# A change to a kernel

A Trainium2 kernel in raw Bass. Each change is traced through the code before it is run; then its result is given, and at the end why.

## The inputs

From the reference program:

~~~python
D_MODEL = 2048
BATCH = 1
SEQ = 256
DEPTH = 2
BLOCK_Q = 128
RMS_EPS = 1e-6
ROPE_THETA = 10000.0
MASK_VALUE = -1e30
DA_HEADS = 8
DA_QK_DIM = 128
DA_V_DIM = 2 * DA_QK_DIM
DA_WIDTH = DA_HEADS * DA_V_DIM
LAMBDA_STD = 0.1
SB_HEADS = 16
SB_HEAD_DIM = 128
SB_WIDTH = SB_HEADS * SB_HEAD_DIM
SEGMENT_SIZES = (
    2 * DA_HEADS * DA_QK_DIM,
    2 * DA_HEADS * DA_QK_DIM,
    DA_WIDTH,
    DA_WIDTH,
    SB_WIDTH,
    SB_WIDTH,
    SB_WIDTH,
    SB_WIDTH,
    D_MODEL,
    D_MODEL,
)
IN_COLS = sum(SEGMENT_SIZES)
N_META = 16
D_MIX = D_MODEL
CONV_W = D_MIX // 4
CONV_K = 31
HEAD_DIM = 64
N_HEADS = (D_MIX // 2) // HEAD_DIM
N_KV = 4
GROUP = N_HEADS // N_KV
ATT_W = N_HEADS * HEAD_DIM
KV_W = N_KV * HEAD_DIM
WINDOW = 128
BLOCK = 128
ROT_DIM = HEAD_DIM // 4
ROPE_THETA_2 = 500000.0
LRU_W = D_MIX // 4
LRU_HEADS = 8
LRU_HEAD_DIM = LRU_W // LRU_HEADS
LRU_CONV_K = 4
LRU_C = 8.0
IN_TOTAL = sum(IN_WIDTHS)
OUT_IN = CONV_W + ATT_W + LRU_W
LN_EPS = 1e-5
def setup_inputs(seed=0):
    out = dict(first_inputs(seed))
    for name, value in second_inputs(seed + 1).items():
        if name != "x":
            out[name + "_2"] = value
    return out
def setup_inputs(seed=0):
    import zlib
    import numpy as np
    out = dict(_drawn_inputs(seed))
    spreads = {}
    factors = {'norm_gain': 3.489,
     'qk_q_gain': 8.0,
     'qk_k_gain': 8.0,
     'lambda_k2': 7.725,
     'subln_gain': 8.0,
     'ln_in_g_2': 2.858,
     'conv_dw_b_2': 8.0,
     'conv_ln_g_2': 52.799,
     'conv_ln_b_2': 51.985,
     'conv_pw_b_2': 38.121,
     'attn_sinks_2': 45.672,
     'lru_conv_b_2': 8.0,
     'lru_ba_2': 200.0,
     'lru_bx_2': 64.0,
     'ln_in_b_2': 4.047}
    for name, (base, spread) in spreads.items():
        noise = np.random.default_rng([zlib.crc32(name.encode()), seed]).standard_normal(out[name].shape)
        drawn = base * np.exp(spread * noise) if base else spread * noise
        out[name] = __import__('jax').numpy.asarray(drawn.astype(out[name].dtype))
    for name, factor in factors.items():
        out[name] = (out[name] * factor).astype(out[name].dtype)
    return out
~~~

## The kernel

This version passes the check below. Parts that the changes do not touch are left out, as marked.

~~~python
from contextlib import ExitStack
import itertools
import math
import numpy as np
import concourse.bass as bass
from concourse import mybir
F32 = mybir.dt.float32
F32R = mybir.dt.float32r
ACT = mybir.ActivationFunctionType
ALU = mybir.AluOpType
AX = mybir.AxisListType
P = 128
DEPTH = 2
D = 2048
SEQ = 256
KC = D // P
NT = SEQ // P
HALF = 1024
RING = 4
# ... lines 20 to 33 left out
META = 16
TOK = META + SEQ
# ... lines 36 to 38 left out
ALPHA = (2.0 * DEPTH) ** 0.25
LRU_C = 8.0
UNITS2 = 14
U2 = DEPTH * UNITS1
HALVES2 = HALVES * UNITS2
KEY, VAL, QUERY, CVAL, CGLU, RX, RGATE, AGATE, CGATE = 0, 2, 4, 12, 16, 20, 24, 28, 36
IN_TILES = [0, 1, 2, 3,  4, 12, 16, 5,  13, 17, 6, 14,  18, 7, 15, 19,  20, 8, 21, 22,
            9, 23, 24, 25,  10, 11, 26, 27,  28, 29, 30, 31,  32, 33, 34, 35,  36, 37, 38, 39]
MADE = [IN_TILES.index(i) + 1 for i in range(40)]
Y_HI = list(range(QUERY, QUERY + 8)) + list(range(RX, RX + 4)) + list(range(CVAL, CVAL + 4))
Y_LO = list(range(AGATE, AGATE + 8)) + list(range(RGATE, RGATE + 4)) + list(range(CGATE, CGATE + 4))
ATT_START, ATT_STEP = 16, 7
FROM = [0] * (DEPTH - 1) + [META]
PAIR = [i + 8 if i < 8 else i - 8 if i < 16 else i for i in range(32)]
E_ID = 0
E_COS = P
E_SIN = E_COS + TOK
E_MASK = E_SIN + TOK
SMETA, S1, S0, S_COLS = 0, META, META + TOK, META + TOK + META + P
E_COLS = E_MASK + S_COLS
R2_DW = 0
R2_DWB = R2_DW + 4 * CONV_K
R2_LNG, R2_LNB, R2_PWB = R2_DWB + 4, R2_DWB + 8, R2_DWB + 12
R2_LRUW = R2_PWB + 4
R2_LRUB = R2_LRUW + 4 * LRU_K
R2_BA, R2_BX, R2_LAM = R2_LRUB + 4, R2_LRUB + 8, R2_LRUB + 12
R2_POSTG = R2_LAM + 4
R2_POSTB = R2_POSTG + KC
R2_SINK = R2_POSTB + KC
# ... lines 68 to 73 stand in the diff
        k, s = n % HALVES2 // HALVES, n % HALVES
        if (s == 7) if k == 0 else (s >= 4) if k == 10 else s % 2:
            tiles += 4 if k == 0 else 1
            table.append((None, tiles))
        else:
            free[s % RING] += 1
            table.append((s % RING, free[s % RING]))
    return table
RELEASED = releases()
SQ_MADE = [2, 2, 5, 5, 8, 8, 11, 11, 3, 6, 9, 12, 13, 14, 15, 16]
class Memory:
    def __init__(self, nc, ctx):
        self.nc, self.ctx = nc, ctx
        self.at = 16512
    def place(self, name, shape, dt=F32, at=None):
        size = -(-4 * int(np.prod(shape[1:])) // 64) * 64
        offset = self.at if at is None else at
        if at is None:
            self.at += size
        return self.nc.alloc_sbuf_tensor_at(name, list(shape), dt, offset=offset)
    def psum(self, name, shape):
        return self.ctx.enter_context(self.nc.psum_tensor(name, list(shape), F32))
    def sem(self, name):
        return self.ctx.enter_context(self.nc.semaphore(name))
    def sems(self, name, n):
        return [self.sem(f"{name}{i}") for i in range(n)]
def build_program(nc, weights, x_in, consts1, params1, kept1, rope1, meta_in, ln_in, consts2, params2,
                  mats2, out):
    with ExitStack() as ctx:
        mem = Memory(nc, ctx)
        sem, sems = mem.sem, mem.sems
# ... lines 105 to 107 left out
        acc = mem.psum("acc", [P, 4, 512])
        work = mem.psum("work", [P, 4, 512])
        raw_loaded = sems("raw_loaded", RING)
        hi_ready = sem("hi_ready")
        split_ready = sem("split_ready")
        split_free = sems("split_free", RING)
        acc_ready = sem("acc_ready")
# ... lines 115 to 123 left out
        kept = mem.place("kept", [P, DEPTH, KC + 2])
# ... lines 125 to 154 left out
        set_loaded, cst_loaded, par_loaded = sem("set_loaded"), sem("cst_loaded"), sem("par_loaded")
        const_set, scale_due = sem("const_set"), sem("scale_due")
        tables_ready, lam_dots, lam_exps, lam_ready = sem("tables_ready"), sem("lam_dots"), sem("lam_exps"), sem("lam_ready")
        x_ss, x_rstd = sem("x_ss"), sem("x_rstd")
        hT_turned, hT_hi, hT_lo = sem("hT_turned"), sem("hT_hi"), sem("hT_lo")
        qk_evac, qk_sq, qk_sum, rotating, qk_rs, qn_ready = (
            sem(n) for n in ("qk_evac", "qk_sq", "qk_sum", "rotating", "qk_rs", "qn_ready"))
        qkT_turned, qkT_copied, scored = sem("qkT_turned"), sem("qkT_copied"), sem("scored")
        maxed, probs, mixing, mixed, aT_turned, aT_copied = (
            sem(n) for n in ("maxed", "probs", "mixing", "mixed", "aT_turned", "aT_copied"))
        sp_steps, sp_ln, sp_sum, sp_ready, cumulated, w_arg, w_ready = (
            sem(n) for n in ("sp_steps", "sp_ln", "sp_sum", "sp_ready", "cumulated", "w_arg", "w_ready"))
        av_ready, o_sq, head_steps, o_rs, u_ready = (sem(n) for n in ("av_ready", "o_sq", "head_steps", "o_rs", "u_ready"))
        uT_turned, uT_hi, uT_lo = sem("uT_turned"), sem("uT_hi"), sem("uT_lo")
        vz_evac, z_tanh, z_half, z_ready = (sem(n) for n in ("vz_evac", "z_tanh", "z_half", "z_ready"))
        gate_tanh, gate_ready, ya_ready, yb_ready, y_ready = (
            sem(n) for n in ("gate_tanh", "gate_ready", "ya_ready", "yb_ready", "y_ready"))
        yT_turned, yT_hi, yT_lo, x_added = sem("yT_turned"), sem("yT_hi"), sem("yT_lo"), sem("x_added")
        mem.at = stack_base + 4 * NT * D
        F = mem.place("F", [P, KC, TOK])
        h2 = [mem.place(f"h2_{s}", [P, KC, TOK], F32R) for s in ("hi", "lo")]
# ... lines 176 to 181 left out
        cst2 = mem.place("cst2", [P, E_COLS])
        mat2 = mem.place("mat2", [P, M_COLS])
        par2 = mem.place("par2", [P, R2_COLS])
# ... lines 185 to 189 left out
        rs2 = mem.place("rs2", [P, TOK])
# ... lines 191 to 193 left out
        ones_d = mem.place("ones_d", [P, P])
# ... lines 195 to 200 left out
        Qc = mem.place("Qc", [P, TOK])
        fsum = mem.place("fsum", [P, TOK])
# ... lines 203 to 206 left out
        sp_t = [small2[:, 16 + 4 * i:20 + 4 * i] for i in range(6)]
        neg_sink = small2[:, 40:56]
        neg_spl = sp_t[0]
        hb_ln = small2[:, 100:104]
        neg_m2, sum2, rec2, dsink, esink = (small2[:, 56 + 6 * i:62 + 6 * i] for i in range(5))
        mean_in, ss_in, var_in, rstd_in = (small2[:, 88 + 3 * i:91 + 3 * i] for i in range(4))
        junk_in = [mem.place(f"junk_in{n}", [P, D], at=stack_base + 4 * NT * D + 3 * 4 * KC * TOK + 4 * D * n) for n in range(3)]
        out_rows = mem.place("out_rows", [P, NT, D], at=stack_base + 4 * NT * D + 3 * 4 * KC * TOK)
        in_sum, in_center, in_ss, in_var = (sem("in_sum"), sem("in_center"), sem("in_ss"), sem("in_var"))
        in_rstd, in_ready, turned2, f_ready = (sem("in_rstd"), sem("in_ready"), sem("turned2"), sem("f_ready"))
        f_hi, f_lo, par2_loaded, in2_loaded = (sem("f_hi"), sem("f_lo"), sem("par2_loaded"), sem("in2_loaded"))
        set2, prep, prep_exp, tile_ready = (sem("set2"), sem("prep"), sem("prep_exp"), sem("tile_ready"))
        tile_copied, tile_added, v2_turned, k2_ready = (sem("tile_copied"), sem("tile_added"), sem("v2_turned"), sem("k2_ready"))
        v2_copied, q_cos, q_ready = sem("v2_copied"), sem("q_cos"), sem("q_ready")
        scored2, attending, a_exp, normed, p_turned = (
            sem("scored2"), sem("attending"), sem("a_exp"), sem("normed"), sem("p_turned"))
        pt_copied, o_ready, o_copied = (sem("pt_copied"), sem("o_ready"), sem("o_copied"))
        glu_ready, conv_done, rconv, gate_ready2 = (sem("glu_ready"), sem("conv_done"), sem("rconv"), sem("gate_ready2"))
        gate_min, gate_tanh2, r_parts, r_gate, r_i, r_decay, r_tanh, r_square, r_rest, r_root = (
            sem(n) for n in ("gate_min", "gate_tanh2", "r_parts", "r_gate", "r_i", "r_decay", "r_tanh", "r_square", "r_rest", "r_root"))
        lru_u, lru_h, lru_y = sem("lru_u"), sem("lru_h"), sem("lru_y")
        silu_tanh, silu_ready, attn_out = sem("silu_tanh"), sem("silu_ready"), sem("attn_out")
        ln_sums, ln_center, ln_sq, ln_var, ln_scaled, ln_half, ln_tanh, ln_out = (
            sem(n) for n in ("ln_sums", "ln_center", "ln_sq", "ln_var", "ln_scaled", "ln_half", "ln_tanh", "ln_out"))
        pw_ready, pw_gated, y2_hi, y2_lo = sem("pw_ready"), sem("pw_gated"), sem("y2_hi"), sem("y2_lo")
        post_fsum, post_mean, post_shift, post_center, post_alpha, post_sq = (
# ... lines 233 to 238 stand in the diff
            x, o = PJ[:, CVAL + ch, :], PJ[:, CGLU + ch, :]
            w = R2_DW + CONV_K * ch + CONV_K - 1 - j
            k = max(j, FROM[l])
            if j == 0:
                return eng.tensor_scalar(o[:, k:TOK], x[:, k:TOK], par2[:, w:w + 1], par2[:, R2_DWB + ch:R2_DWB + ch + 1],
                                         ALU.mult, ALU.add)
            return eng.scalar_tensor_tensor(o[:, k:TOK], x[:, k - j:TOK - j], par2[:, w:w + 1], o[:, k:TOK], ALU.mult, ALU.add)
        R_M, R_T, CO, RG = PJ[:, 0:4, :], PJ[:, RX:RX + 4, :], PJ[:, CGLU:CGLU + 4, :], PJ[:, RGATE:RGATE + 4, :]
        AG = [PJ[:, AGATE + 4 * a:AGATE + 4 * a + 4, :] for a in range(2)]
        CG = PJ[:, CGATE:CGATE + 4, :]
        def of_tokens(l, i):
            return FROM[l] if QUERY <= i < QUERY + 8 or i >= RGATE else 0
        def score_parts(l):
            return ((S1, S0), (S0, S_COLS)) + (() if FROM[l] else ((SMETA, S1),))
        def masking(l, c):
            parts = len(score_parts(l))
            each = [1, parts, 1, 1, 1, 1]
            count = sum(8 * (len(score_parts(m)) + 5) for m in range(l)) + sum(each) * c
            return list(itertools.accumulate(each, initial=count))[1:]
        def exps_made(l, c):
            return sum(8 * (2 * len(score_parts(m)) + 1) for m in range(l)) + (2 * len(score_parts(l)) + 1) * (c + 1)
        def scaled(l, c):
            return sum(16 * len(score_parts(m)) for m in range(l)) + 2 * len(score_parts(l)) * (c + 1)
        block = ctx.enter_context(nc.Block())
        n_halves = weights.shape[0]
        def kind_of(l, i, kind):
# ... lines 265 to 278 left out
        def _(sp):
# ... lines 280 to 302 left out
        def _(pool):
# ... lines 304 to 375 left out
            for l in range(DEPTH):
# ... lines 377 to 383 left out
            pool.wait_ge(x_added, 4 * DEPTH)
            pool.dma_start(cst2[:, :], consts2).then_inc(in2_loaded, 16)
# ... lines 386 to 388 left out
            pool.memset(ones_d[:, :], 1.0 / D).then_inc(set2, 1)
# ... lines 390 to 398 left out
            def prepare(l):
                pool.wait_ge(f_lo, KC * (l + 1))
                pool.dma_start(par2[:, :], params2[bass.ds(l, 1), :, :].rearrange("a p n -> p (a n)")).then_inc(par2_loaded, 16)
# ... lines 402 to 408 left out
                lam = par2[:, R2_LAM:R2_LAM + 4]
                e, z, zz, poly, big = sp_t[1:6]
                chain(scale(hb, par2[:, R2_BA:R2_BA + 8], 0.5, None, ALU.mult))
                chain(scale(neg_sink, par2[:, R2_SINK:R2_SINK + 16], -1.0, None, ALU.mult))
                chain(scale(hb_ln, par2[:, R2_LNB:R2_LNB + 4], 0.5, None, ALU.mult))
# ... lines 414 to 433 left out
            def cos_part(l, c):
                pool.wait_ge(tile_copied, 40 * l + MADE[QUERY + c])
                pool.wait_ge(q_ready, 3 * (8 * l + c))
                k = FROM[l]
                pool.tensor_tensor(Qc[:, k:TOK], PJ[:, QUERY + c, k:TOK], cst2[:, E_COS + k:E_COS + TOK], ALU.mult).then_inc(q_cos, 1)
            for l in range(DEPTH):
# ... lines 440 to 443 left out
        def _(act):
# ... lines 445 to 455 left out
            def split2(n):
                use, slot = HALVES * U2 + n, n % RING
                act.wait_ge(raw_loaded[slot], 16 * (use // RING + 1))
                if n >= RING:
                    of, count = RELEASED[n - RING]
                    act.wait_ge(tile_ready if of is None else split_free[of], count)
# ... lines 462 to 484 left out
            def first_step(m):
# ... lines 486 to 489 left out
                for t in range(NT):
                    act.activation(rows[:, t, :], X[:, t, :], ACT.Square, accum_out=ssx[:, t:t + 1]).then_inc(x_ss, 1)
# ... lines 492 to 498 left out
            def evac_vz(m):
                u = first_unit(m, None) + 1
                act.wait_ge(acc_ready, u + 1)
                for t in range(NT):
                    ins = act.activation(VZ[:, t, :, :].rearrange("p a n -> p (a n)"), acc[:, 2 + t, :], ACT.Copy,
# ... lines 504 to 507 left out
            def evac_qk(m):
                u = first_unit(m, None)
                act.wait_ge(acc_ready, u + 1)
                for t in range(NT):
                    ins = act.activation(QK[:, t, :, :].rearrange("p a n -> p (a n)"), acc[:, t, :], ACT.Copy,
# ... lines 513 to 521 left out
            def softmax(m):
                act.wait_ge(maxed, 2 * (m["k"] + 1))
                for a in range(2):
                    for t, (lo, hi) in enumerate(((0, 256), (256, 384))):
                        c = 2 * t + a
                        act.activation(SM[:, a, lo:hi], SM[:, a, lo:hi], ACT.Exp, bias=neg_max[:, c:c + 1],
                                       accum_out=psums[:, c:c + 1]).then_inc(probs, 1)
            def softplus(m):
# ... lines 530 to 535 left out
                act.activation(SM[:, :, :], SM[:, :, :], ACT.Ln, bias=1.0).then_inc(sp_ln, 1)
# ... lines 537 to 539 left out
            def square_o(m):
                act.wait_ge(av_ready, m["n"] + 1)
                for t in range(NT):
                    act.activation(SM[:, t, 0:256], work[:, 1, 256 * t:256 * t + 256], ACT.Square,
# ... lines 544 to 574 left out
            def evac_gate(l, j, b):
                act.wait_ge(acc_ready, UNITS1 * l + 2 * HEADS + 4 * j + b + 1)
                act.wait_ge((ya_ready, yb_ready)[b], 4 * l + j)
                for t in range(NT):
                    ins = act.activation(gate[b][:, t, :], acc[:, 2 * b + t, :], ACT.Tanh, scale=half_rstdx[:, t:t + 1])
# ... lines 580 to 591 left out
            for l in range(DEPTH):
# ... lines 593 to 610 left out
                for n in range(3):
                    for f in (2 * n, 2 * n + 1):
                        split(g0 + 16 + n, 13 + f % 2, 14 + f % 2)
                        if l + 1 < DEPTH:
                            h_hi(l + 1, f)
                    split(g0 + 16 + n, 15, 21 if n < 2 else 16)
            def square_in(n, src, rows_n):
                act.wait_ge(in_center, n + 1)
                act.activation(junk_in[n][0:rows_n, :], src, ACT.Square, accum_out=ss_in[0:rows_n, n:n + 1]).then_inc(in_ss, 1)
# ... lines 620 to 624 left out
            for c in range(KC):
                act.wait_ge(f_ready, c + 1)
                act.activation(h2[0][:, c, :], F[:, c, :], ACT.Copy).then_inc(f_hi, 1)
                if c in (4, 6, 8, 10):
                    split2(RING + (c - 4) // 2)
            def copy_tile(l, t):
# ... lines 631 to 633 left out
                src = work[:, t, k:TOK] if t < 4 else acc[:, (t - 4) % 3, k:TOK]
# ... lines 635 to 640 left out
            def exps(l, c):
                act.wait_ge(attending, masking(l, c)[2])
                for q, (lo, hi) in enumerate(score_parts(l)):
                    for a in range(2):
                        x, i = SS[:, a, lo:hi], 2 * q + a
                        act.activation(x, x, ACT.Exp, bias=neg_m2[:, i:i + 1], accum_out=sum2[:, i:i + 1]).then_inc(a_exp, 1)
# ... lines 647 to 654 left out
            def copy_pt(l, c):
                act.wait_ge(p_turned, 8 * l + c + 1)
                act.activation(PT[:, :, :], work[:, 1:3, 0:384], ACT.Copy).then_inc(pt_copied, 1)
                for a in range(2):
                    act.activation(PTm[:, a, FROM[l]:TOK], work[:, 3 * a, FROM[l]:TOK], ACT.Copy).then_inc(pt_copied, 1)
            def copy_o(l, c):
                act.wait_ge(o_ready, 8 * l + c + 1)
                act.activation(PJ[:, QUERY + c, FROM[l]:TOK], work[:, 0, FROM[l]:TOK], ACT.Copy).then_inc(o_copied, 1)
            def lru_gate(l, n):
# ... lines 664 to 668 left out
                act.activation(dst, acc[:, 3, 0:TOK], ACT.Tanh, scale=0.5, bias=hb[:, 4 * b + j:4 * b + j + 1])\
                    .then_inc(gate_tanh2, 1)
            def silu(l, n, x, last):
                act.wait_ge(tile_copied, 40 * l + MADE[last])
                act.wait_ge(silu_ready, 4 * l + n)
                act.activation(TT[:, :, FROM[l]:TOK], x[:, :, FROM[l]:TOK], ACT.Tanh).then_inc(silu_tanh, 1)
            def square(l, T):
                act.wait_ge(tile_added, KC * l + T + 1)
                act.activation(sqf[:, T, FROM[l]:TOK], F[:, T, FROM[l]:TOK], ACT.Square).then_inc(post_sq, 1)
            def after(l, g):
                k = FROM[l]
# ... lines 680 to 720 left out
                if g == 66:
                    act.activation(CV[:, :, :], R_T, ACT.Square).then_inc(r_square, 1)
# ... lines 723 to 730 left out
                if g == 74:
                    act.wait_ge(ln_center, l + 1)
                    act.activation(LNT[:, :, k:TOK], CO[:, :, k:TOK], ACT.Square).then_inc(ln_sq, 1)
                if g == 76:
                    silu(l, 2, AG[1], AGATE + 7)
                if g == 77:
                    act.wait_ge(ln_var, l + 1)
                    act.activation(rs2[:, k:TOK], rs2[:, k:TOK], ACT.Sqrt).then_inc(norm_root, 1)
# ... lines 739 to 741 left out
                if g == 79:
                    act.wait_ge(ln_scaled, 4 * (l + 1))
                    for a in range(4):
                        act.activation(PJ[:, CGLU + a, k:TOK], PJ[:, CGLU + a, k:TOK], ACT.Identity, scale=0.5,
                                       bias=hb_ln[:, a:a + 1]).then_inc(ln_half, 1)
# ... lines 747 to 753 left out
                    silu(l, 3, CG, CGATE + 3)
                if g in (85, 86):
                    a = 2 * (g - 85)
                    act.wait_ge(pw_gated, 4 * l + a + 2)
                    act.activation(PJr[:, CVAL + a:CVAL + a + 2, k:TOK], PJ[:, CGATE + a:CGATE + a + 2, k:TOK], ACT.Copy).then_inc(y2_hi, 1)
                if g in (104, 106, 108, 110):
                    p = (g - 104) // 2
                    act.wait_ge(post_center, 4 * l + p + 1)
                    act.activation(sqf[:, 2 * p:2 * p + 2, k:TOK], F[:, 2 * p:2 * p + 2, k:TOK], ACT.Square).then_inc(post_sq, 2)
                    square(l, 8 + p)
            def copy_out(q):
                act.wait_ge(turned2, KC + 2 * q + 1)
                act.activation(out_rows[:, 0, 512 * q:512 * q + 512], acc[:, 2 * q % 4, :], ACT.Copy).then_inc(out_copied, 1)
            for l in range(DEPTH):
                last = l == DEPTH - 1
                for g in range(HALVES, HALVES2):
                    split2(HALVES2 * l + g)
                    after(l, g)
                n = HALVES2 * (l + 1)
                if not last:
                    split2(n)
                square(l, 12)
                square(l, 13)
                if not last:
                    split2(n + 1)
                    split2(n + 2)
                square(l, 14)
# ... lines 781 to 793 stand in the diff
                                       bias=par2[:, R2_POSTB + c:R2_POSTB + c + 1]).then_inc(f_ready, 1)
                    if not last:
                        act.wait_ge(f_ready, KC * (l + 1) + 2 * p + 2)
                        act.activation(h2[0][:, 2 * p:2 * p + 2, :], F[:, 2 * p:2 * p + 2, :], ACT.Copy).then_inc(f_hi, 2)
                        if 2 <= p < 6:
                            split2(n + 2 + p)
                    elif p % 2:
                        copy_out(p // 2)
        @block.vector
        def _(dve):
            def split(u, a, b):
                for s in range(a, b):
                    use = HALVES * u + s
                    dve.wait_ge(hi_ready, use + 1)
                    dve.tensor_tensor(w_lo[:, s % RING, :], raw[:, s % RING, :], w_hi[:, s % RING, :], ALU.subtract)\
                        .then_inc(split_ready, 1)
            def h_lo(l, f):
                dve.wait_ge(hT_hi, 8 * l + f + 1)
                for c in (2 * f, 2 * f + 1):
                    ins = dve.scalar_tensor_tensor(
                        hT[1][:, c, :], work[:, f % 4, c % 2 * SEQ:(c % 2 + 1) * SEQ],
                        kept[:, l, c:c + 1], hT[0][:, c, :], ALU.mult, ALU.subtract)
                ins.then_inc(hT_lo, 1)
            def layer_start(l):
                u = UNITS1 * l
                if l == 0:
# ... lines 820 to 828 left out
            def first_step(m):
# ... lines 830 to 842 left out
                dve.tensor_scalar(neg_lam, lam_exp[:, 1:2], lam_exp[:, 0:1], kept[:, l, KC:KC + 1],
                                  ALU.subtract, ALU.subtract).then_inc(lam_ready, 1)
# ... lines 845 to 857 left out
            def mix_maps(m):
                k = m["k"]
                dve.wait_ge(probs, 4 * (k + 1))
                dve.reciprocal(precip, psums).then_inc(mixing, 1)
# ... lines 862 to 897 left out
            def u_lo(m):
# ... lines 899 to 901 left out
                dve.tensor_tensor(lo[:, c, :], work[:, 0, :].rearrange("p (c n) -> p c n", c=2), hi[:, c, :], ALU.subtract)\
# ... lines 903 to 923 left out
            def branch(l, j, b):
# ... lines 925 to 927 left out
                if b == 0:
                    dve.tensor_tensor(y, acc[:, 0:2, :], gate[0][:, :, :], ALU.mult).then_inc(ya_ready, 1)
                else:
                    dve.tensor_tensor(yB[:, :, :], acc[:, 2:4, :], gate[1][:, :, :], ALU.mult).then_inc(yb_ready, 1)
# ... lines 932 to 934 left out
            def y_lo(l, f):
                dve.wait_ge(yT_hi, 8 * l + f + 1)
                dve.tensor_tensor(uaT[1][:, 2 * f:2 * f + 2, :], work[:, f % 4, :].rearrange("p (c n) -> p c n", c=2),
                                  uaT[0][:, 2 * f:2 * f + 2, :], ALU.subtract).then_inc(yT_lo, 1)
            def add_x(l, n):
# ... lines 940 to 942 left out
                dve.tensor_tensor(x, acc[:, 2 * b:2 * b + 2, :], x, ALU.add).then_inc(x_added, 1)
# ... lines 944 to 950 left out
            for l in range(DEPTH):
# ... lines 952 to 970 left out
                for n in range(3):
                    add_x(l, n)
                    split(g0 + 16 + n, 12, 13)
                    for f in (2 * n, 2 * n + 1):
                        split(g0 + 16 + n, 13 + f % 2, 14 + f % 2)
                        if l + 1 < DEPTH:
                            h_lo(l + 1, f)
                    split(g0 + 16 + n, 15, 20 if n < 2 else 16)
                if l + 1 < DEPTH:
                    split(g0 + 20, 0, 3)
                add_x(l, 3)
            dve.wait_ge(x_added, 4 * DEPTH)
# ... lines 983 to 988 left out
            for n, (src, r) in enumerate(groups):
# ... lines 990 to 992 left out
                dve.tensor_scalar(src, src, mean_in[0:r, n:n + 1], None, ALU.subtract).then_inc(in_center, 1)
# ... lines 994 to 1001 left out
            for c in range(KC):
                dve.wait_ge(turned2, c + 1)
                dve.tensor_scalar(F[:, c, :], acc[:, c % 4, 0:TOK], gin[:, c:c + 1], gin[:, KC + c:KC + c + 1],
                                  ALU.mult, ALU.add).then_inc(f_ready, 1)
                if c:
                    dve.wait_ge(f_hi, c)
                    dve.tensor_tensor(h2[1][:, c - 1, :], F[:, c - 1, :], h2[0][:, c - 1, :], ALU.subtract).then_inc(f_lo, 1)
                if c in (4, 6, 8, 10):
                    split2(RING + (c - 4) // 2)
            dve.wait_ge(f_hi, KC)
            dve.tensor_tensor(h2[1][:, KC - 1, :], F[:, KC - 1, :], h2[0][:, KC - 1, :], ALU.subtract).then_inc(f_lo, 1)
            def keys(l):
                dve.wait_ge(tile_copied, 40 * l + MADE[KEY + 1])
                x = PJ[:, KEY:KEY + 2, :]
                cos, sin = (cst2[:, e:e + TOK].unsqueeze(1).to_broadcast([P, 2, TOK]) for e in (E_COS, E_SIN))
# ... lines 1017 to 1022 left out
            def query(l, c):
# ... lines 1024 to 1027 left out
                k = FROM[l]
                dve.stream_shuffle(Qr[:, k:TOK], PJ[:, QUERY + c, k:TOK], PAIR).then_inc(q_ready, 1)
                dve.wait_ge(q_ready, 3 * n - 2)
                dve.tensor_tensor(Qr[:, k:TOK], Qr[:, k:TOK], cst2[:, E_SIN + k:E_SIN + TOK], ALU.mult).then_inc(q_ready, 1)
                dve.wait_ge(q_ready, 3 * n - 1)
                dve.wait_ge(q_cos, n)
                dve.tensor_tensor(Qr[:, k:TOK], Qr[:, k:TOK], Qc[:, k:TOK], ALU.add).then_inc(q_ready, 1)
            def mask_scores(l, c):
# ... lines 1036 to 1040 left out
                mask = cst2[:, E_MASK + first:E_MASK + S_COLS].unsqueeze(1).to_broadcast([P, 2, S_COLS - first])
# ... lines 1042 to 1052 left out
                dve.tensor_tensor(d3, m3, sink, ALU.subtract).then_inc(attending, 1)
            def sum_exps(l, c):
# ... lines 1055 to 1059 left out
                dve.reciprocal(rec2[:, 0:q], sum2[:, 0:q]).then_inc(attending, 1)
# ... lines 1061 to 1072 left out
            def short_conv(l, ch):
                x = PJ[:, RX + ch, :]
                for j in range(LRU_K):
                    w = par2[:, R2_LRUW + LRU_K * ch + LRU_K - 1 - j:R2_LRUW + LRU_K * ch + LRU_K - j]
# ... lines 1077 to 1080 left out
                    else:
                        dve.wait_ge(tile_copied, 40 * l + MADE[RX + ch])
                        dve.tensor_scalar(RC[:, ch, :], x, w, par2[:, R2_LRUB + ch:R2_LRUB + ch + 1], ALU.mult, ALU.add)\
                            .then_inc(rconv, 1)
            def lru_min(l, j):
                dve.wait_ge(gate_ready2, 8 * l + 2 * j + 1)
                dve.tensor_scalar(PJ[:, j, :], acc[:, 3, 0:TOK], par2[:, R2_BA + j:R2_BA + j + 1], 0.0, ALU.add, ALU.min)\
                    .then_inc(gate_min, 1)
            def silu(l, n, x):
                dve.wait_ge(silu_tanh, 4 * l + n + 1)
                x = x[:, :, FROM[l]:TOK]
                dve.scalar_tensor_tensor(x, TT[:, :, FROM[l]:TOK], 1.0, x, ALU.add, ALU.mult).then_inc(silu_ready, 1)
            def attention_out(l, a):
                dve.wait_ge(o_copied, 8 * l + 4 * (a + 1))
                dve.wait_ge(silu_ready, 4 * l + 2 + a)
                x = AG[a][:, :, FROM[l]:TOK]
                dve.tensor_tensor(x, x, PJ[:, QUERY + 4 * a:QUERY + 4 * a + 4, FROM[l]:TOK], ALU.mult).then_inc(attn_out, 1)
            def lo_part(l, n, hi, y, width=4):
                dve.wait_ge(y2_hi, 5 * l + n)
                k = FROM[l]
                x = PJr[:, y:y + width, k:TOK]
                dve.tensor_tensor(x, PJ[:, y:y + width, k:TOK], PJr[:, hi:hi + width, k:TOK], ALU.subtract).then_inc(y2_lo, 1)
            def after(l, g):
                k = FROM[l]
# ... lines 1105 to 1149 left out
                if g == 73:
                    dve.wait_ge(ln_sums, 2 * l + 1)
                    m = acc[:, 3, k:TOK].unsqueeze(1).to_broadcast([P, 4, TOK - k])
# ... lines 1153 to 1155 left out
                if g == 76:
                    dve.wait_ge(ln_sums, 2 * (l + 1))
                    dve.tensor_scalar(rs2[:, k:TOK], acc[:, 3, k:TOK], 4.0, LN_EPS, ALU.mult, ALU.add).then_inc(ln_var, 1)
# ... lines 1159 to 1163 left out
                if g == 78:
                    dve.wait_ge(norm_root, 2 * l + 1)
                    dve.reciprocal(rs2[:, k:TOK], rs2[:, k:TOK]).then_inc(norm_rs, 1)
                    dve.wait_ge(norm_rs, 2 * l + 1)
                    for a in range(4):
                        co = PJ[:, CGLU + a, k:TOK]
                        dve.scalar_tensor_tensor(co, co, par2[:, R2_LNG + a:R2_LNG + a + 1], rs2[:, k:TOK], ALU.mult, ALU.mult)\
# ... lines 1171 to 1179 left out
                if g == 84:
                    silu(l, 3, CG)
                    dve.wait_ge(silu_ready, 4 * (l + 1))
                    for j in range(4):
                        dve.wait_ge(pw_ready, 4 * l + j + 1)
                        x = PJ[:, CGATE + j, k:TOK]
                        dve.scalar_tensor_tensor(x, work[:, j, k:TOK], par2[:, R2_PWB + j:R2_PWB + j + 1], x, ALU.add, ALU.mult)\
# ... lines 1187 to 1194 left out
                if g == 101:
                    dve.wait_ge(post_mean, l + 1)
                    dve.tensor_scalar(Qc[:, k:TOK], work[:, 0, k:TOK], 2.0, None, ALU.mult).then_inc(post_shift, 1)
                    dve.wait_ge(post_shift, 2 * l + 1)
                    alpha_tile(l, 8)
                if g in (102, 104, 106, 108):
                    p = (g - 102) // 2
                    f = F[:, 2 * p:2 * p + 2, k:TOK]
                    dve.tensor_tensor(f, f, Qc[:, k:TOK].unsqueeze(1).to_broadcast([P, 2, TOK - k]), ALU.subtract)\
# ... lines 1204 to 1209 left out
                    alpha_tile(l, 14)
                    alpha_tile(l, 15)
            def alpha_tile(l, T):
                k = FROM[l]
                dve.scalar_tensor_tensor(F[:, T, k:TOK], F[:, T, k:TOK], ALPHA, Qc[:, k:TOK], ALU.mult, ALU.subtract)\
                    .then_inc(post_alpha, 1)
            def add_tile(l, T):
                dve.wait_ge(tile_ready, 56 * l + 40 + T + 1)
                k = FROM[l]
                f, a = F[:, T, k:TOK], acc[:, T % 4, k:TOK]
                if T < 8:
                    dve.scalar_tensor_tensor(f, f, ALPHA, a, ALU.mult, ALU.add).then_inc(tile_added, 1)
                else:
                    dve.wait_ge(post_alpha, 8 * l + T - 7)
                    dve.tensor_tensor(f, f, a, ALU.add).then_inc(tile_added, 1)
                if T % 8 == 0 or T == 15:
                    return
                dve.wait_ge(tile_added, KC * l + T + 1)
                at = 13 * l + (T - 1 if T < 8 else T - 2)
                dve.wait_ge(post_fsum, at)
                before = F[:, T - 1, k:TOK] if T % 8 == 1 else fsum[:, k:TOK]
                dve.tensor_tensor(fsum[:, k:TOK], before, f, ALU.add).then_inc(post_fsum, 1)
            def subtract(l, p, token):
                f = F[:, 2 * p:2 * p + 2, token:TOK]
                d = Qc[:, token:TOK].unsqueeze(1).to_broadcast([P, 2, TOK - token])
                dve.tensor_tensor(f, f, d, ALU.subtract).then_inc(post_sub, 1)
# ... lines 1236 to 1243 stand in the diff
                dve.tensor_tensor(h2[1][:, c, :], F[:, c, :], h2[0][:, c, :], ALU.subtract).then_inc(f_lo, 2)
            def copy_out(q):
                dve.wait_ge(turned2, KC + 2 * q + 2)
                dve.tensor_copy(out_rows[:, 1, 512 * q:512 * q + 512], acc[:, (2 * q + 1) % 4, :]).then_inc(out_copied2, 1)
            for l in range(DEPTH):
                last = l == DEPTH - 1
                for g in range(HALVES, HALVES2):
                    split2(HALVES2 * l + g)
                    after(l, g)
                n = HALVES2 * (l + 1)
                if not last:
                    split2(n)
                    split2(n + 1)
                add_tile(l, 14)
                if not last:
                    split2(n + 2)
                add_tile(l, 15)
                token = FROM[l]
# ... lines 1262 to 1284 stand in the diff
                        copy_out(p // 2 - 2)
                if not last:
                    low(l, KC // 2 - 1)
            copy_out(2)
            copy_out(3)
        @block.tensor
        def _(pe):
            def product(u, stat, s, b):
                pe.wait_ge(split_ready, HALVES * u + s + 1)
                for kk in range(2):
                    kc = 2 * s + kk
                    for t in range(NT):
                        token = slice(t * P, t * P + P)
                        hi, lo = (w[:, s % RING, 512 * kk:512 * kk + 512] for w in (w_hi, w_lo))
                        o = acc[:, 2 * b + t, :]
                        pe.matmul(o, stat[0][:, kc, token], hi, start=(kc == 0), stop=False)
                        pe.matmul(o, stat[0][:, kc, token], lo, start=False, stop=False)
                        ins = pe.matmul(o, stat[1][:, kc, token], hi, start=False, stop=(kc == KC - 1))
                ins.then_inc(acc_ready if s == HALVES - 1 else split_free[s % RING], 1)
            def halves(u, stat, a, b, parts=None):
                for s in range(a, b):
                    if parts is not None:
                        sem_, before = parts
                        pe.wait_ge(sem_, before + s + 1)
                    product(u + s // HALVES, stat, s % HALVES, s // HALVES)
            def turn_h(l, f):
                if l:
# ... lines 1312 to 1442 left out
            for l in range(DEPTH):
# ... lines 1444 to 1465 left out
                for n in range(1, 4):
# ... lines 1467 to 1471 left out
                    for f in (2 * n - 2, 2 * n - 1):
                        if l + 1 < DEPTH:
# ... lines 1474 to 1479 left out
            ident2 = cst2[:, E_ID:E_ID + P]
            def turn_x(c):
                if c >= 4:
                    pe.wait_ge(f_ready, c - 3)
                feature = slice(c * P, c * P + P)
                pe.transpose(acc[:, c % 4, 0:META], meta_rows[:, feature], ident2[0:META, 0:META])
                for t in range(NT):
                    o = META + t * P
                    ins = pe.transpose(acc[:, c % 4, o:o + P], X[:, t, feature], ident2)
                ins.then_inc(turned2, 1)
            def first_half(l, s):
                pe.wait_ge(split_ready, HALVES * U2 + HALVES2 * l + s + 1)
                for kk in range(2):
                    kc = 2 * s + kk
                    pe.wait_ge(f_lo, KC * l + kc + 1)
                    for m in range(4):
# ... lines 1496 to 1498 left out
                        pe.matmul(o, hi, h2[0][:, kc, :], start=(kc == 0), stop=False)
                        pe.matmul(o, hi, h2[1][:, kc, :], start=False, stop=False)
                        ins = pe.matmul(o, lo, h2[0][:, kc, :], start=False, stop=(kc == KC - 1))
# ... lines 1502 to 1507 left out
            def tile_half(l, k, s, bank, hh, stat, token):
                pe.wait_ge(split_ready, HALVES * (U2 + UNITS2 * l + k) + s + 1)
                o = acc[:, bank, token:TOK]
                for kk in range(8):
# ... lines 1512 to 1515 left out
                    x_hi, x_lo = (x[:, token:TOK] for x in stat(kc))
# ... lines 1517 to 1520 left out
            def of_h(kc):
                return h2[0][:, kc, :], h2[1][:, kc, :]
# ... lines 1523 to 1531 left out
            def scores(l, c):
# ... lines 1533 to 1544 left out
                if FROM[l] == 0:
                    ins = pair(SMETA, S1, 0, META, False)
                ins.then_inc(scored2, 1)
            def turn_p(l, c):
# ... lines 1549 to 1551 left out
                for a in range(2):
                    s, main, meta = SS[:, a, :], work[:, 1 + a, :], work[:, 3 * a, :]
                    if FROM[l] == 0:
# ... lines 1555 to 1561 left out
            def values(l, c):
# ... lines 1563 to 1570 left out
                pair(FROM[l], 2, PTm[:, :, FROM[l]:TOK], True, False)
# ... lines 1572 to 1574 left out
            def lru_gate(l, n):
# ... lines 1576 to 1582 left out
                pe.matmul(acc[:, 3, 0:TOK], mat2[:, w:w + P], RC[:, j, :], start=True, stop=True).then_inc(gate_ready2, 1)
            def feature_sum(l, src):
                for a in range(4):
                    ins = pe.matmul(acc[:, 3, FROM[l]:TOK], ones_d[:, :], src[:, a, FROM[l]:TOK], start=(a == 0), stop=(a == 3))
                ins.then_inc(ln_sums, 1)
            def pointwise(l):
                for j in range(4):
                    for a in range(4):
                        ins = pe.matmul(work[:, j, FROM[l]:TOK], mat2[:, M_PW + 512 * a + P * j:M_PW + 512 * a + P * j + P],
                                        PJ[:, CGLU + a, FROM[l]:TOK], start=(a == 0), stop=(a == 3))
                    ins.then_inc(pw_ready, 1)
            def square_sum(l, T):
                pe.wait_ge(post_sq, KC * l + SQ_MADE[T])
                return pe.matmul(work[:, 1, FROM[l]:TOK], ones_d[:, :], sqf[:, T, FROM[l]:TOK], start=(T == 0), stop=(T == 15))
            def after(l, g):
# ... lines 1598 to 1606 left out
                    turn_p(l, c)
                if 40 <= g <= 54 and g % 2 == 0:
                    lru_gate(l, (g - 40) // 2)
                if g == 69:
                    pe.wait_ge(conv_done, 4 * CONV_K * (l + 1))
                    pe.wait_ge(gate_tanh2, 8 * (l + 1))
                    pe.wait_ge(gate_min, 4 * (l + 1))
                    feature_sum(l, CO)
                if g == 72:
                    pe.wait_ge(ln_sq, l + 1)
                    feature_sum(l, LNT)
                if g == 79:
                    pe.wait_ge(ln_out, l + 1)
                    pe.wait_ge(o_copied, 8 * (l + 1))
                    pointwise(l)
                if g == 97:
                    pe.wait_ge(post_fsum, 13 * l + 7)
                    pe.wait_ge(pw_gated, 4 * (l + 1))
                    k = FROM[l]
                    pe.matmul(work[:, 0, k:TOK], ones_d[:, :], fsum[:, k:TOK], start=True, stop=True).then_inc(post_mean, 1)
                if g in (102, 104, 106, 108):
                    T = g - 102
                    square_sum(l, T)
                    square_sum(l, T + 1)
                    square_sum(l, 8 + T // 2)
            for n in range(4):
                turn_x(n)
            for l in range(DEPTH):
                if l:
                    pe.wait_ge(post_var, 2 * l)
                for s in range(HALVES):
                    first_half(l, s)
                for k in range(1, 10):
                    for s in range(HALVES):
                        t = 4 * k + s // 2
                        if s % 2 == 0 and t >= 7:
                            pe.wait_ge(tile_copied, 40 * l + t - 2)
                        tile_half(l, k, s, (t - 4) % 3, s % 2, of_h, of_tokens(l, IN_TILES[t]))
                        after(l, HALVES * k + s)
                for s in range(HALVES):
                    m = s % 4
                    if s < 3:
                        pe.wait_ge(tile_copied, 40 * l + 38 + s)
                    if s == 3:
                        pe.wait_ge(ln_var, l + 1)
                    tile_half(l, 10, s, m, s // 4, of_y, FROM[l])
                for k in range(11, UNITS2):
                    for s in range(HALVES):
                        T = 4 * (k - 10) + s // 2
                        if s % 2 == 0:
                            pe.wait_ge(tile_added, KC * l + T - 3)
                        tile_half(l, k, s, T % 4, s % 2, of_y, FROM[l])
                        after(l, HALVES * k + s)
                square_sum(l, 12)
                square_sum(l, 13)
                pe.wait_ge(post_fsum, 13 * (l + 1))
                of = slice(FROM[l], TOK)
                pe.matmul(work[:, 0, of], ones_d[:, :], fsum[:, of], start=True, stop=False)
                square_sum(l, 14)
# ... lines 1666 to 1671 stand in the diff
                if g >= 4:
                    pe.wait_ge(out_copied2 if t else out_copied, q - 1)
                for a in range(4):
                    ins = pe.transpose(acc[:, g % 4, P * a:P * a + P], F[:, 4 * q + a, META + t * P:META + t * P + P], ident2)
                ins.then_inc(turned2, 1)
def halves_of(w, columns):
    k, n = w.shape
    w = w[:, columns] if columns is not None else w
    w = w.reshape(k // (2 * P), 2, P, w.shape[1] // 512, 512)
    return w.transpose(3, 0, 2, 1, 4).reshape(-1, P, HALF)
def stack1_columns():
    seg = D
    a = np.arange(D).reshape(8, 256)
    cols = []
    for base in (0, 4 * seg):
        for i in range(8):
            cols += [base + s * seg + a[i] for s in range(4)]
    return np.concatenate(cols), 8 * seg
def stack1_weights(w_in, w_a, w_b, w_out):
    cols, gates = stack1_columns()
    parts = [halves_of(w_in, cols)]
    for j in range(4):
        block = np.arange(512 * j, 512 * j + 512)
        parts += [halves_of(w_in, gates + block), halves_of(w_in, gates + D + block),
                  halves_of(w_a, block), halves_of(w_b, block)]
    parts.append(halves_of(w_out, None))
# ... lines 1698 to 1719 left out
    scale = np.array([P ** -0.5, 1.0], np.float32)
# ... lines 1721 to 1755 left out
def stack2_consts():
# ... lines 1757 to 1767 left out
    c[:, E_COS:E_COS + TOK], c[:, E_SIN:E_SIN + TOK] = cos, sin
# ... lines 1769 to 1794 left out
def kernel(**inputs):
# ... lines 1796 to 1799 left out
    for l in range(DEPTH):
        weights += stack1_weights(a["w_in"][l], a["w_branch_a"][l], a["w_branch_b"][l], a["w_out"][l])
    for l in range(DEPTH):
        weights += stack2_weights(a["w_in_2"][l], a["w_out_2"][l])
    arrays = {
# ... lines 1805 to 1807 left out
        "params1": np.stack([stack1_params(l, a) for l in range(DEPTH)]),
        "kept1": np.stack([stack1_kept(l, a) for l in range(DEPTH)], axis=1),
# ... lines 1810 to 1813 left out
        "params2": np.stack([stack2_params(l, a) for l in range(DEPTH)]),
        "mats2": np.stack([stack2_mats(l, a) for l in range(DEPTH)]),
# ... lines 1816 to 1825 left out
~~~

## The check

Each version is built for the chip and then run in the instruction-level simulator with its race detector on. The run must end, and the outputs must be finite and agree with the reference within bounds. A version can fail by a data race, a semaphore race, a deadlock, NaN or inf, wrong values, a read of memory that it has not written, or a refusal by the build. The simulator fills memory that was never written with NaN and refuses most reads of bytes that still belong to an earlier tile.

## Change 1, to the kernel above

~~~diff
--- before.py
+++ after.py
@@ -68,6 +68,7 @@
 R2_COLS = R2_SINK + 16
 M_PW, M_WA, M_WX, M_COLS = 0, 4 * 512, 4 * 512 + 4 * P, 4 * 512 + 8 * P
 PREP = 32
+WARM = 9
 def releases():
     free, tiles, table = [2 * U2, 2 * U2, 2 * U2, U2], 0, []
     for n in range(DEPTH * HALVES2):
@@ -233,6 +234,7 @@
             sem(n) for n in ("post_fsum", "post_mean", "post_shift", "post_center", "post_alpha", "post_sq"))
         post_delta, post_ss, post_var, post_sub, post_mul = (
             sem(n) for n in ("post_delta", "post_ss", "post_var", "post_sub", "post_mul"))
+        post_first = sem("post_first")
         norm_root, norm_rs = sem("norm_root"), sem("norm_rs")
         out_copied, out_copied2, out_stored = sem("out_copied"), sem("out_copied2"), sem("out_stored")
         def conv_tap(eng, l, ch, j):
@@ -781,13 +783,20 @@
                 act.wait_ge(set2, 5)
                 act.activation(small2[:, 1:2], small2[:, 2:3], ACT.Sqrt)
                 square(l, 15)
+                act.wait_ge(post_delta, l + 1)
+                act.activation(fsum[:, FROM[l]:TOK], work[:, 0, FROM[l]:TOK], ACT.Square).then_inc(post_var, 1)
                 act.wait_ge(post_var, 2 * (l + 1))
                 act.activation(rs2[:, FROM[l]:TOK], rs2[:, FROM[l]:TOK], ACT.Sqrt).then_inc(norm_root, 1)
                 if not last:
                     split2(n + 3)
                 k = FROM[l]
-                for p in range(KC // 2):
-                    act.wait_ge(post_mul, 8 * l + p + 1)
+                if not last:
+                    for c in range(2):
+                        act.wait_ge(post_first, 2 * l + c + 1)
+                        act.activation(h2[0][:, c, :], F[:, c, :], ACT.Identity, scale=par2[:, R2_POSTG + c:R2_POSTG + c + 1],
+                                       bias=par2[:, R2_POSTB + c:R2_POSTB + c + 1]).then_inc(f_hi, 1)
+                for p in range(0 if last else 1, KC // 2):
+                    act.wait_ge(post_mul, 7 * l + p + (1 if FROM[l] else 0))
                     for c in (2 * p, 2 * p + 1):
                         f = F[:, c, k:TOK]
                         act.activation(f, f, ACT.Identity, scale=par2[:, R2_POSTG + c:R2_POSTG + c + 1],
@@ -1236,8 +1245,24 @@
             def multiply(l, p, token):
                 f = F[:, 2 * p:2 * p + 2, token:TOK]
                 r = rs2[:, token:TOK].unsqueeze(1).to_broadcast([P, 2, TOK - token])
-                dve.wait_ge(post_sub, 8 * l + p + 1)
+                dve.wait_ge(post_sub, 9 * l + p + (1 if FROM[l] else 2))
                 dve.tensor_tensor(f, f, r, ALU.mult).then_inc(post_mul, 1)
+            def first_block_of(l, c):
+                f = F[:, c, :]
+                dve.tensor_tensor(f, f, Qc[:, :], ALU.subtract).then_inc(post_sub, 1)
+                if c == 0:
+                    dve.wait_ge(norm_root, 2 * l + 2)
+                    dve.reciprocal(rs2[:, :], rs2[:, :]).then_inc(norm_rs, 1)
+                    dve.wait_ge(norm_rs, 2 * l + 2)
+                dve.wait_ge(post_sub, 9 * l + c + 1)
+                dve.tensor_tensor(f, f, rs2[:, :], ALU.mult).then_inc(post_first, 1)
+            def first_low(l, c):
+                dve.wait_ge(f_hi, KC * (l + 1) + c + 1)
+                f = F[:, c, :]
+                dve.tensor_scalar(f, f, par2[:, R2_POSTG + c:R2_POSTG + c + 1], par2[:, R2_POSTB + c:R2_POSTB + c + 1],
+                                  ALU.mult, ALU.add).then_inc(f_ready, 1)
+                dve.wait_ge(f_ready, KC * (l + 1) + c + 1)
+                dve.tensor_tensor(h2[1][:, c, :], f, h2[0][:, c, :], ALU.subtract).then_inc(f_lo, 1)
             def low(l, p):
                 dve.wait_ge(f_hi, KC * (l + 1) + 2 * p + 2)
                 c = slice(2 * p, 2 * p + 2)
@@ -1262,23 +1287,27 @@
                 dve.wait_ge(post_delta, l + 1)
                 of = slice(token, TOK)
                 dve.tensor_copy(Qc[:, of], work[:, 0, of]).then_inc(post_shift, 1)
-                dve.wait_ge(post_shift, 2 * l + 2)
-                dve.tensor_tensor(fsum[:, of], Qc[:, of], Qc[:, of], ALU.mult).then_inc(post_var, 1)
                 dve.wait_ge(post_var, 2 * l + 1)
                 dve.wait_ge(post_ss, l + 1)
                 dve.scalar_tensor_tensor(rs2[:, of], work[:, 1, of], LN_EPS, fsum[:, of], ALU.add, ALU.subtract).then_inc(post_var, 1)
-                subtract(l, 0, token)
-                subtract(l, 1, token)
-                dve.wait_ge(norm_root, 2 * l + 2)
-                dve.reciprocal(rs2[:, of], rs2[:, of]).then_inc(norm_rs, 1)
-                dve.wait_ge(norm_rs, 2 * l + 2)
-                multiply(l, 0, token)
+                dve.wait_ge(post_shift, 2 * l + 2)
+                if last:
+                    subtract(l, 0, token)
+                    dve.wait_ge(norm_root, 2 * l + 2)
+                    dve.reciprocal(rs2[:, of], rs2[:, of]).then_inc(norm_rs, 1)
+                    dve.wait_ge(norm_rs, 2 * l + 2)
+                    multiply(l, 0, token)
+                else:
+                    for c in range(2):
+                        first_block_of(l, c)
+                    for c in range(2):
+                        first_low(l, c)
                 for p in range(1, KC // 2):
-                    if p > 1:
-                        subtract(l, p, token)
+                    subtract(l, p, token)
                     multiply(l, p, token)
+                    if not last and p > 1:
+                        low(l, p - 1)
                     if not last:
-                        low(l, p - 1)
                         if 2 <= p < 7:
                             split2(n + 1 + p)
                     elif p in (4, 6):
@@ -1666,6 +1695,9 @@
                 pe.wait_ge(tile_added, KC * (l + 1))
                 pe.matmul(work[:, 0, of], ones_d[:, :], F[:, KC - 1, of], start=False, stop=True).then_inc(post_delta, 1)
                 square_sum(l, 15).then_inc(post_ss, 1)
+                if l + 1 < DEPTH:
+                    for _ in range(WARM):
+                        pe.matmul(acc[:, 3, 0:TOK], ones_d[:, :], cst2[:, E_COS:E_COS + TOK], start=True, stop=True)
             for g in range(8):
                 t, q = g % 2, g // 2
                 pe.wait_ge(f_ready, KC * DEPTH + 4 * q + 4)
~~~

### Trace

1. Hunks in order.
- `WARM = 9`: a Python constant.
- `post_first`: a new semaphore.
- ACT tail: Square of `work[:, 0]` into `fsum`, incrementing `post_var`. For layer 0, two Identity activations write `h2[0]` chunks 0 and 1 directly, and the main loop starts at p=1 with a new `post_mul` count.
- DVE helpers: `multiply` has a new `post_sub` count, and `first_block_of` and `first_low` touch F, Qc, rs2, par2, h2[1], `f_ready` and `f_lo`.
- DVE tail: the `fsum` multiply is removed, the `post_shift` wait moves down, and p=0 goes through the new helpers when l=0.
- PE: nine matmuls into `acc[:, 3, 0:272]`.

2. `post_sub`. Layer 0: `first_block_of` adds 1 for c=0 and 1 for c=1, then p=1..7 add 7, total 9. `multiply` waits `9 * l + p + 2`: p=1 needs 3, p=4 needs 6, p=7 needs 9. Layer 1 has FROM=16, so it waits `9 + p + 1`: p=0 needs 10, p=7 needs 17. Each value is reached exactly by the subtraction just before it. Inside the helper, c=0 waits 1 and c=1 waits 2. Counts agree.

3. `post_mul`. Layer 0 makes 7 increments (p=1..7) and ACT waits p, so p=1 needs 1 and p=7 needs 7. Layer 1 makes 8 and ACT waits `7 + p + 1`, 8 through 15. Exact.

4. Can `f_ready`, now incremented by two engines in layer 0, be met by the wrong increment? It stands at 16 after the first norm. `first_low` raises it to 17 and 18 and waits for those values. ACT's first increment, at p=1, needs `post_mul` 1, which DVE makes only after both `first_low` calls. ACT then waits 16+2+2=20, which is 18 plus its own two. p=7 needs 32. Layer 1 runs on to 48, and the final turns need 32+16 at q=3. The increments are ordered.

5. `f_hi` and `f_lo`. ACT raises `f_hi` to 17 and 18 after `post_first` 1 and 2, then by 2 for each p=1..7, ending at 32. `first_low` waits 17 and 18. `low(l, p)` waits 16+2p+2: 20 for p=1, 32 for p=7. `f_lo` gets 1+1+14=16, ending at 32. `low` runs for p=1..6 inside the loop and 7 after it, so no chunk is skipped. `prepare(1)` on pool waits `f_lo` 32 before reloading `par2`. By then DVE's reads are past, and ACT's reads precede `f_hi` 32. Closed.

6. Does DVE overwrite F while ACT still reads it? `first_low` rewrites `F[:, c, :]` only after `f_hi` 17+c, and that increment belongs to the activation that reads it. DVE's own earlier multiply is covered through `post_first`, ACT and `f_hi`. `h2[1] = f - h2[0]` waits for `f_ready`. Differences in rounding between the ACT and DVE affine end up in the low part, so the split sum stays right.

7. Can the ring of splits lock? ACT's `split2(n+4)` at p=2 needs PE to finish `first_half(1, 0)`, whose needs are `f_lo` 18 and its split. Both exist before DVE's loop. ACT's p=3 split needs half 1, hence `f_lo` 20, which `low(0, 1)` supplies at DVE's p=2 after `f_hi` 20 from ACT's p=1. DVE's `split2(n+4)` at p=3 needs ACT's p=2 split. The chain moves on. The `norm_root` wait in `first_block_of` needs ACT's Sqrt, which needs `post_var` 2. DVE has made that already.

8. `post_var` and `fsum`. ACT waits `post_delta, l + 1`, writes `fsum` and raises `post_var` to 2l+1. DVE waits for that, then raises it to 2l+2. The matmul reading `fsum` precedes the one that increments `post_delta`, and the Trainium skill's TensorE page says matmuls complete in program order. DVE's last `fsum` write, at T=14, was awaited by PE through `post_fsum, 13 * (l + 1)`. T=15 returns before touching `fsum`. No hazard on those bytes.

9. The warm matmuls. `acc[:, 3]` was last read by `add_tile(l, 15)`, and PE has waited `tile_added` 16(l+1). `cst2` and `ones_d` already fed earlier PE work. The output is 272 columns in one bank, with start and stop set. Nobody reads it, and later real writers of that bank are on PE too. PE's next-layer writes wait on `post_var` 2, behind DVE's copy and ACT's Square. Closed.

10. Who uses the bank of `work[:, 0]` after `post_delta`? ACT: `act.wait_ge(post_delta, l + 1)` then `act.activation(fsum[...], work[:, 0, ...], ACT.Square)`. DVE: `dve.wait_ge(post_delta, l + 1)` then `dve.tensor_copy(Qc[:, of], work[:, 0, of])`. `work` is `[P, 4, 512]` in fp32, so index 0 is one 2 KiB bank over all four quadrants. Does a line order the two reads?
- ACT does not wait `post_shift`.
- DVE's wait on `post_var` 2l+1 stands after its copy.
- ACT's earlier `square(l, 15)` needs only `tile_added`, so it can finish before `post_delta`. PE must still run the delta matmul after that same `tile_added`.

Both engines are then released by one increment and stream 272 columns (256 in layer 1) from the same bank. The removed form read PSUM on DVE alone and squared `Qc` in SBUF. The Trainium skill's PSUM page states that a ScalarE read with a VectorE read on one bank and quadrant at once raises `PSUM_COLLISION`, reads against reads included, and returns wrong data. The data is read-only here, so an ordinary race on bytes is absent. The bank conflict remains open.

11. Is the neighbouring bank affected? DVE's read of `work[:, 1]` waits `post_ss`, and ACT touches no PSUM after its Square in that stretch. Only bank 0 is shared.

12. Weighing: counts, ring, low parts and warm matmuls all close. The unordered ACT and DVE reads of `work[:, 0]` stand in both layers, with no wait between them, and are met first at the end of layer 0. The forecast is a PSUM bank conflict reported as a race. The doubt is whether the detector counts two reads of one bank.

Verdict before the run: it fails with a data race (chance of passing: 42 in 100).

### Result

The version failed with a data race.

~~~text
PsumBankConflict: PSUM bank conflict (core 0): Activation READ(work) and the earlier DVE READ(work) both use PSUM bank 4, partitions 0-31, and nothing orders them: the earlier instruction is DVE instruction #1700 and engine Activation is only synchronized with DVE instructions through #1699.
Prior Instruction I-6533 : DVE TensorCopy wait:S[post_delta]>=1 out=[dt.float32@Qc_106_set:[[272, 128], [1, 272]]] in=[dt.float32@work_set:[[2048, 128], [1, 272]]]  update:S[post_shift]++1
Current Instruction I-3279 : ACT Activation wait:S[post_delta]>=1 out=[dt.float32@fsum_107_set:[[272, 128], [1, 272]]] in=[dt.float32@work_set:[[2048, 128], [1, 272]], 0, 1, 0] func=ActivationFunctionType.Square  update:S[post_var]++1
~~~

## Trying a fix

Step 10 found this fault: PSUM bank 4 is `work[:, 0]`, read by DVE's TensorCopy #1700 and ACT's Square, both released by `post_delta` 1. ACT knows DVE only through #1699. ACT must wait for the copy's own increment, `post_shift` 2l+2, keeping its Square.

~~~diff
--- before.py
+++ after.py
@@ -785,4 +785,5 @@
                 square(l, 15)
                 act.wait_ge(post_delta, l + 1)
+                act.wait_ge(post_shift, 2 * l + 2)
                 act.activation(fsum[:, FROM[l]:TOK], work[:, 0, FROM[l]:TOK], ACT.Square).then_inc(post_var, 1)
                 act.wait_ge(post_var, 2 * (l + 1))
~~~

`post_shift` rises once at g=101 and once at the copy, so 2l+2 means the copy has finished before the Square reads the bank. DVE needs only `post_delta` for that copy, so no cycle arises, and its later read of `work[:, 1]` uses another bank. PE's next-layer writes still follow `post_var` 2. The remaining risk is a second fault that the conflict hid in layer 0's new first-block path. Chance of passing: 88 in 100.

The patched version passed the check.

The pass confirms that the copy's `post_shift` increment orders the two reads in both layers; the patched version was not run on a chip. The patch cures the fault and keeps the Square on ACT, the early first blocks and the warm matmuls. The only overlap it gives up is that of the Square with the copy, which is the fault itself. That `post_shift` rises nowhere else is not shown for the left-out lines; the printed waits for 2l+1 and 2l+2 fit two increments a layer. Moving DVE's copy behind its existing `post_var` 2l+1 wait would be another place.

## Why change 1 failed

The rule comes from the Trainium skill's PSUM page: two engines may not use one bank and quadrant at once, reads included. Before the change DVE alone read the bank at this point: it copied `work[:, 0]` to `Qc` and squared `Qc` in SBUF, so no edge towards ACT was needed.

A chip would be exposed too: the page measured ScalarE-read with VectorE-read raising `PSUM_COLLISION` and mostly wrong data. The changed kernel was not run on a chip.

The trace in hindsight. The forecast was right, and step 10 decided it. The result settles step 12's doubt: the detector does count two reads of one bank. The layer 1 conflict that step 12 adds was not seen by itself, since the message names only layer 0's pair.

To carry over. When work is moved to another engine and now reads PSUM, list every other engine's access to that bank, reads included. Two accesses by different engines to one bank and quadrant need an order between them; here one increment released both readers and nothing else ordered them.
